# A change to a kernel

A Trainium2 kernel in raw Bass. Each change is traced through the code before it is run; then its result is given, and at the end why.

## The inputs

From the reference program:

~~~python
D_MODEL = 2048
BATCH = 1
SEQ = 512
DEPTH = 2
D_MIX = D_MODEL
N_GROUPS = 4
GROUP_W = D_MIX // N_GROUPS
ROPE_THETA = 500000.0
NORM_EPS = 1e-6
Q_BLOCK = 128
RW_HEAD = 64
RW_HEADS = GROUP_W // RW_HEAD
RW_DECAY_LORA = 32
RW_A_LORA = 32
RW_V_LORA = 32
RW_GN_EPS = 64e-5
RW_COLS = 3 * GROUP_W + RW_DECAY_LORA + RW_A_LORA
ML_HEADS = 4
ML_HEAD = GROUP_W // ML_HEADS
ML_CONV = 4
ML_CHUNK = 64
ML_COLS = 4 * GROUP_W + 2 * ML_HEADS
MLA_HEADS = 4
MLA_V = GROUP_W // MLA_HEADS
MLA_NOPE = 128
MLA_ROPE = 64
MLA_QK = MLA_NOPE + MLA_ROPE
MLA_Q_LORA = 384
MLA_KV_LORA = 256
MLA_COLS = MLA_Q_LORA + MLA_KV_LORA + MLA_ROPE
DA_HEADS = 4
DA_V = GROUP_W // DA_HEADS
DA_QK = DA_V // 2
DA_ROT = DA_QK // 4
DA_COLS = 3 * GROUP_W
IN_WIDTHS = (D_MIX, RW_COLS, ML_COLS, MLA_COLS, DA_COLS)
N_IN = sum(IN_WIDTHS)
kernel_name = 'hybrid_rwkv7_mlstm_mla_diffattn_parallel_heads'
~~~

The reference program's inputs, by name, type and shape:

~~~text
x: float32 [1, 512, 2048]
norm_g: float32 [2, 2048]
w_in: float32 [2, 2048, 7944]
w_out: float32 [2, 2048, 2048]
branch_beta: float32 [2, 4]
rw_mu: float32 [2, 1600]
rw_w0: float32 [2, 512]
rw_w_up: float32 [2, 32, 512]
rw_a0: float32 [2, 512]
rw_a_up: float32 [2, 32, 512]
rw_v0: float32 [1, 512]
rw_v_dn: float32 [1, 512, 32]
rw_v_up: float32 [1, 32, 512]
rw_k_k: float32 [2, 512]
rw_k_a: float32 [2, 512]
rw_r_k: float32 [2, 8, 64]
rw_ln_w: float32 [2, 512]
rw_ln_b: float32 [2, 512]
ml_conv_w: float32 [2, 4, 1024]
ml_conv_b: float32 [2, 1024]
ml_i_b: float32 [2, 4]
ml_f_b: float32 [2, 4]
ml_norm_g: float32 [2, 512]
mla_q_norm_g: float32 [2, 384]
mla_kv_norm_g: float32 [2, 256]
mla_w_q_b: float32 [2, 384, 768]
mla_w_kv_b: float32 [2, 256, 1024]
mla_q_g: float32 [2, 192]
mla_k_g: float32 [2, 192]
da_q_g: float32 [2, 64]
da_k_g: float32 [2, 64]
da_lq1: float32 [2, 64]
da_lk1: float32 [2, 64]
da_lq2: float32 [2, 64]
da_lk2: float32 [2, 64]
da_sub_g: float32 [2, 128]
~~~

## The kernel

This version passes the check below. Parts that the changes do not touch are left out, as marked.

~~~python
from contextlib import ExitStack
import math
import numpy as np
import concourse.bass as bass
from concourse import mybir
BF16 = mybir.dt.bfloat16
F32 = mybir.dt.float32
F32R = mybir.dt.float32r
ALU = mybir.AluOpType
ACT = mybir.ActivationFunctionType
AX = mybir.AxisListType.X
P = 128
D, T, DEPTH = 2048, 512, 2
NT = T // P
KT = D // P
G = 512
EPS = 1e-6
GN_EPS = 64e-5
HEADS = 4
# ... lines 20 to 25 stand in the diff
RW0 = D
RW_COLS = 3 * G + 64
ML0 = RW0 + RW_COLS
MLA0 = ML0 + 4 * G + 8
DA0 = MLA0 + 704
N_IN = DA0 + 3 * G
LANE = 32
PIECES = (
    [[(MLA0, G)]]
    + [[(MLA0 + 512, P + 64), (RW0 + 3 * G, 64), (ML0 + 4 * G, LANE)]]
# ... lines 36 to 55 left out
ALL_STEPS = STEPS + len(OUT)
HI_FIRST, HI_LAST = 2 * KT, STEPS + EARLY + 4
N_RAW, N_SPLIT = 6, 4
SPLIT_AHEAD = STEPS + EARLY + 2
LOADED_AHEAD = SPLIT_AHEAD + N_RAW
STORE_LATER = KT + N_RAW + N_SPLIT - 3
Y_LOADS = STEPS - KT + 3 + N_RAW + N_SPLIT
def tiles_of(g):
    return 3 if g == G_MISC else 4
ROWS_OF_MEAN = (slice(0, 3), slice(3, 4))
PROJ_TILES = [(n, m) for n in range(STEPS) for m in range(tiles_of(n // KT))]
OUT_TILES = [(n, m) for n in range(STEPS, STEPS + EARLY) for m in range(4)]
FILL = dict(
# ... lines 69 to 75 stand in the diff
    da_first=20, da_sums=(14, 10, 10, 10), da_scores=(6, 6, 6, 6), da_half=(15, 17, 17, 17), da_turned=(3, 3, 3, 3),
    da_osq=(3, 4, 3, 3), da_gate=(9, 8, 9, 10))
COLS, _at = {}, 0
for _name, _n in (("rw_mu", 13), ("rw_w0", 4), ("rw_a0", 4), ("rw_v0", 4), ("rw_k_k", 4), ("rw_k_a", 4),
                  ("rw_r_k", 4), ("rw_ln_w", 4), ("rw_ln_b", 4), ("ml_conv_w", 32), ("ml_conv_b", 8),
                  ("ml_norm_g", 4), ("mla_q_norm_g", 3), ("mla_kv_norm_g", 2), ("mla_q_g", 2),
                  ("mla_k_g", 2), ("da_q_g", 1), ("da_k_g", 1), ("da_q_g_swapped", 1), ("da_k_g_swapped", 1), ("da_sub_g", 1), ("norm_g", 16),
                  ("gate_bias", 1), ("lambdas", 4)):
    COLS[_name] = _at
    _at += _n
# ... lines 86 to 88 left out
for _name, _n in (("ident", P), ("ones", P), ("bones", P), ("eps", 2),
                  ("mask_b", P), ("mask_k", P), ("levels", 5 * 64), ("level1", 64), ("reset", T),
                  ("eye64", 64),
# ... lines 92 to 98 left out
RW_CONST = (ALWAYS, CONST["neg"][0])
# ... lines 100 to 103 left out
def constants():
# ... lines 105 to 108 left out
    put("ident", np.eye(P))
# ... lines 110 to 117 left out
    put("levels", np.concatenate([
        (s // (2 * b) == t // (2 * b)) & (s // b % 2 == 1) & (t // b % 2 == 0) for b in LEVELS], 1) * 1.0)
    put("level1", ((t == s + 1) & (s % 2 == 0)) * 1.0)
    put("reset", np.tile((np.arange(T) % RW_CHUNK != 0) * 1.0, (P, 1)))
    put("eye64", (r % 64 == np.arange(64)[None, :]) * 1.0)
# ... lines 123 to 177 left out
def planned():
    left, plan = PROJ_TILES + OUT_TILES, {}
    def place(name, h=0, j=0, through=None):
        if through is None:
            n = FILL[name][h] if isinstance(FILL[name], tuple) else FILL[name]
        else:
            n = sum(step < (through + 1) * KT for step, _ in left)
        plan[name, h, j] = left[:n]
        del left[:n]
        assert name[:3] == "da_" or all(step < STEPS for step, _ in plan[name, h, j]), name
    for k in range(4, KT):
        place("begin", 0, k)
    place("to_misc", through=G_MISC)
    for name in ("la_first", "la_sums", "la_v"):
        place(name)
    for h in range(HEADS):
        for name in ("la_heads", "la_qk", "la_probs", "la_turned"):
            place(name, h)
        if h == 0:
            place("to_z_la", through=G_Z_LA)
        place("la_gate", h)
    place("to_v", through=G_V)
    place("to_k", through=G_K)
    place("rw_first")
    for h in range(4):
        for name in ("rw_lora", "rw_factors", "rw_turned"):
# ... lines 204 to 213 stand in the diff
            place("rw_state", h, j)
        for name in ("rw_state_last", "rw_carried"):
            place(name, h)
        if h == 0:
            place("to_z_rw", through=G_Z_RW)
        place("rw_gate", h)
    place("to_mlo", through=G_MLO)
    place("ml_first")
    for h in range(HEADS):
        for name in ("ml_qk", "ml_s"):
            place(name, h)
        if h == 0:
            place("to_z_ml", through=G_Z_ML)
        for name in ("ml_h", "ml_gate", "ml_rest"):
            place(name, h)
    place("to_dak", through=G_DAK)
    place("to_z_da", through=G_Z_DA)
    place("da_first")
    for h in range(HEADS):
        for name in ("da_sums", "da_scores", "da_half"):
            place(name, h)
        if h == 0:
            place("to_dav", through=G_DAV)
        for name in ("da_turned", "da_osq", "da_gate"):
            place(name, h)
# ... lines 239 to 247 left out
def build(nc, a, out):
    with ExitStack() as ctx:
        def sb(name, shape, dt=F32):
            return ctx.enter_context(nc.sbuf_tensor(name, shape, dt))
        def sem(name):
            return ctx.enter_context(nc.semaphore(name))
# ... lines 254 to 288 left out
        ps = ctx.enter_context(nc.psum_tensor("ps", [P, 4, 512], F32))
# ... lines 290 to 294 left out
        ident, ones, bones = const("ident"), const("ones"), const("bones")
# ... lines 296 to 329 left out
        rw_bonus = rg(T)
        rw_abv = rg(NT, 2, P)
        rw_bnT, rw_ktT, rw_vT = rg(NT, P), rg(NT, P), rg(NT, P)
        rw_gb, rw_gk = rg(8, P), rg(8, P)
        rw_wup, rw_vup = rg(G), rg(G)
        rw_vdn = rg(4, 32)
        rw_z, rw_yo = rg(T), rg(T)
        rw_wl = rg(NCH)
        rw_vmean = rg(NT, 2)
# ... lines 339 to 344 stand in the diff
        rw_st = carve(rw_bn_at, NCH + 1, 64)
        rw_yl, rw_e, rw_vd = rw_kf, rw_w, rw_d
        y_parts = ps[:, 2:4, 256:512].rearrange("p c (i t) -> p c i t", i=NT)
        mask_b = const("mask_b", rw_const, RW_CONST[0])
        mask_k = const("mask_k", rw_const, RW_CONST[0])
        levels = const("levels", rw_const, RW_CONST[0])
        level1 = const("level1", rw_const, RW_CONST[0])
        reset = const("reset", rw_const, RW_CONST[0])
        eye64 = const("eye64", rw_const, RW_CONST[0])
# ... lines 354 to 418 left out
        carry = ones[:, 0:1].to_broadcast([P, T])
# ... lines 420 to 468 left out
        s_rw_turned = sem("rw_turned")
        s_rw_turned_copied = sem("rw_turned_copied")
        s_rw_bonus_sum = sem("rw_bonus_sum")
        s_rw_v_copied = sem("rw_v_copied")
        s_rw_gram = sem("rw_gram")
        s_rw_gram_masked = sem("rw_gram_masked")
        s_rw_xt_first = sem("rw_xt_first")
        s_rw_xt_turned = sem("rw_xt_turned")
        s_rw_x_first = sem("rw_x_first")
# ... lines 478 to 486 stand in the diff
        s_rw_local = sem("rw_local")
        s_rw_local_ready = sem("rw_local_ready")
        s_rw_h_copied = sem("rw_h_copied")
        s_rw_state_mm = sem("rw_state_mm")
        s_rw_state_ready = sem("rw_state_ready")
        s_rw_carried = sem("rw_carried")
        s_rw_y_squared = sem("rw_y_squared")
        s_rw_var = sem("rw_var")
        s_rw_rstd = sem("rw_rstd")
# ... lines 496 to 561 left out
        def steps_of_weights():
            for g, pieces in enumerate(PIECES):
                for k in range(KT):
                    yield "w_in", k, pieces
# ... lines 566 to 568 left out
        widths = [sum(width for _, width in pieces) for _, _, pieces in weight_steps]
        raw_count, raw_target = [0] * N_RAW, []
        for n, (_, _, pieces) in enumerate(weight_steps):
            raw_count[n % N_RAW] += 16 * len(pieces)
            raw_target.append(raw_count[n % N_RAW])
        for layer in range(DEPTH + 1):
# ... lines 575 to 582 left out
            with nc.Block() as block:
                @block.sync
                def _(sp):
                    def store_group(g):
                        for m in range(tiles_of(g)):
                            rows = 2 * LANE if g == G_MISC and m == 2 else P
                            sp.wait_ge(s_proj_copied, tiles_before(g) + m + 1)
                            sp.dma_start(p_dram[4 * g + m, 0:rows], stage[0:rows, m, :]).then_inc(s_stored[m], 16)
# ... lines 591 to 593 left out
                    for at_all in range(tail_base + LOADED_AHEAD if tail else 0, loaded_to):
                        n = at_all % ALL_STEPS
                        source, k, pieces = weight_steps[at_all]
# ... lines 597 to 599 left out
                        part, early = divmod(n - Y_LOADS, 3)
                        if 0 <= part < 4 and early == 0:
                            ks = slice(3 * part, 3 * part + 3)
                            sp.wait_ge(s_split_used, base + STEPS - KT + 3 * part + 3)
                            if part == 0:
                                sp.wait_ge(s_y_kept, 32 * EARLY_K)
                            sp.dma_start(h_hi[:, ks, :].bitcast(F32), y_hi_dram[ks].rearrange("k p t -> p k t")
                                         ).then_inc(s_y_loaded[part], 16)
                            sp.dma_start(h_lo[:, ks, :].bitcast(F32), y_lo_dram[ks].rearrange("k p t -> p k t")
                                         ).then_inc(s_y_loaded[part], 16)
# ... lines 610 to 612 left out
                        for c0, width in pieces:
# ... lines 614 to 618 left out
                def _(pool):
                    for at_all in range(tail_base + SPLIT_AHEAD if tail else 0, split_to):
# ... lines 621 to 623 left out
                        of, n = divmod(at_all, ALL_STEPS)
# ... lines 625 to 627 left out
                        if HI_FIRST <= n < HI_LAST:
                            nc.gpsimd.tensor_scalar(hi, src, 1.0, None, ALU.mult).then_inc(s_hi_split, 1)
                            pool.wait_ge(s_hi_split, of * (HI_LAST - HI_FIRST) + n - HI_FIRST + 1)
                        else:
                            pool.wait_ge(s_hi_by_act, of * by_act + (n + 1 if n < HI_FIRST else n + 1 - (HI_LAST - HI_FIRST)))
                        if n // KT == G_MISC:
                            gates = slice(2 * P, 2 * P + LANE)
# ... lines 635 to 639 left out
                def _(pe):
                    mm, turn = nc.tensor.matmul, nc.tensor.transpose
                    def project(n, m):
# ... lines 643 to 651 left out
                        part = slice(m * P, (m + 1) * P)
                        h1, h2 = h_hi[:, k, :], h_lo[:, k, :]
                        if g in TOKEN_MAJOR:
                            products = ((h1[:, part], w1), (h1[:, part], w2), (h2[:, part], w1))
                        else:
                            products = ((w1[:, part], h1), (w2[:, part], h1), (w1[:, part], h2))
                        rows = slice(0, P)
                        if g == G_MISC and m == 2:
                            both = w1[:, 2 * P:2 * P + 2 * LANE]
                            rows, products = slice(0, 2 * LANE), ((both, h1), (both, h2))
                        for j, (lhsT, rhs) in enumerate(products):
                            if g == 0 and m == 0 and j == 2:
                                pe.wait_ge(s_h_split, k + 1)
                            last = mm(ps_proj[rows, m, :], lhsT, rhs, start=(k == 0 and j == 0),
# ... lines 666 to 693 left out
                    def fill(name, h=0, j=0):
                        for n, m in PLAN[name, h, j]:
                            (project if n < STEPS else out_early)(n, m)
# ... lines 697 to 715 left out
                    for i in range(NT):
                        if not tail:
                            pe.wait_ge(s_x_loaded[i], 16)
                        for k in range(4):
                            last = turn(ps[:, k, i * P:(i + 1) * P], x_tok[:, i, k * P:(k + 1) * P], ident)
# ... lines 721 to 727 left out
                    for k in range(4, KT):
                        pe.wait_ge(s_h_scaled, k - 3)
                        for i in range(NT):
                            last = turn(ps[:, k % 4, i * P:(i + 1) * P], x_tok[:, i, k * P:(k + 1) * P], ident)
# ... lines 732 to 741 left out
                    for half in (slice(0, 64), slice(64, P)):
# ... lines 743 to 758 left out
                    def turn_probs(n, probs, pt, v, h, name):
                        for j in range(NT):
                            for i in range(j, NT):
                                last = turn(ps[:, j, i * P:(i + 1) * P], probs[:, i, j * P:(j + 1) * P], ident)
# ... lines 763 to 769 left out
                    for h in range(HEADS):
# ... lines 771 to 774 left out
                        own = slice(64 * (h % 2), 64 * (h % 2) + 64)
                        other = slice(64 - 64 * (h % 2), P - 64 * (h % 2))
# ... lines 777 to 788 left out
                        for i in range(NT):
                            qs = slice(i * P, (i + 1) * P)
                            last = mm(ps[:, 3, i:i + 1], la_hsq[:, 0, qs], ones[:, 0:1], start=True, stop=True)
                        last.then_inc(s_la_sums, 1)
                        if h % 2 == 0:
                            for half in (slice(0, 64), slice(64, P)):
# ... lines 795 to 798 left out
                        for i in range(NT):
                            qs, ks = slice(i * P, (i + 1) * P), slice(0, (i + 1) * P)
                            mm(ps[:, i, ks], la_q[:, qs], la_k[:, ks], start=True, stop=False)
                        for i, rows, q_pe in ((0, own, la_qp), (1, other, la_qs), (3, own, la_qp), (2, other, la_qs)):
                            qs, ks = slice(i * P, (i + 1) * P), slice(0, (i + 1) * P)
                            mm(ps[:, i, ks], q_pe[rows, qs], la_kp[rows, ks], start=False, stop=False)
                        for i in range(NT):
                            qs = slice(i * P, (i + 1) * P)
# ... lines 807 to 824 left out
                    for hp in range(4):
                        if hp:
                            pe.wait_ge(s_y_ready, 4 + hp)
                        cols = slice(hp * P, (hp + 1) * P)
# ... lines 829 to 838 left out
                        for i in range(NT):
                            turn(ps[:, 0, i * P:(i + 1) * P], rw_ar[:, i, 0, :], ident)
                            turn(ps[:, 1, i * P:(i + 1) * P], rw_bn[:, i * P:(i + 1) * P], ident)
                            turn(ps[:, 2, i * P:(i + 1) * P], rw_kt[:, i * P:(i + 1) * P], ident)
                            last = turn(ps[:, 3, i * P:(i + 1) * P], rw_v[:, hp, 1 + i * P:1 + (i + 1) * P], ident)
# ... lines 844 to 847 left out
                        halves = (slice(0, 64), slice(64, P))
                        for f, factor in enumerate((rw_beta, rw_kappa)):
                            for i in range(NT):
                                for c, chunk in enumerate(halves):
                                    for h, half in enumerate(halves):
                                        last = mm(ps[chunk, 2 * f + h, i * P:(i + 1) * P],
                                                  factor[half, i * P + 64 * c:i * P + 64 * c + 64],
                                                  rw_ar[half, i, :, chunk], start=True, stop=True)
                            last.then_inc(s_rw_gram, 1)
                        fill("rw_gram", hp)
                        pe.wait_ge(s_rw_xt_first, hp + 1)
# ... lines 859 to 922 stand in the diff
                                last = mm(ps[o, 1, i * P:(i + 1) * P], rw_xt[q, 4 + i, :], rw_abv[q, i, 1, :],
                                          start=True, stop=True)
                        last.then_inc(s_rw_pu_mm, 1)
                        fill("rw_pu", hp)
                        pe.wait_ge(s_rw_pu_ready, 2 * hp + 2)
                        quarters = [(c, q, h, half) for c, q in enumerate(halves) for h, half in enumerate(halves)]
                        for i in range(NT):
                            own = slice(i * 64, (i + 1) * 64)
                            for c, q, h, half in quarters:
                                mm(ps[half, 2 + c, own], rw_pu[q, 4 * h + i, 0:64], rw_gb[q, 4 * h + i, 64:P],
                                   start=True, stop=True)
                        for i in range(NT):
                            fed = slice(256 + i * 64, 256 + (i + 1) * 64)
                            for c, q, h, half in quarters:
                                mm(ps[half, 2 + c, fed], rw_vT[q, i, half], rw_gk[q, 4 * h + i, 64:P],
                                   start=(i == 0), stop=False)
                            for c, q, h, half in quarters:
                                mm(ps[half, 2 + c, fed], rw_pu[q, 4 * h + i, 64:P], rw_gb[q, 4 * h + i, 64:P],
                                   start=False, stop=False)
                        fill("rw_outer", hp)
                        for i in range(NT):
# ... lines 944 to 946 left out
                            for c, q, h, half in quarters:
                                mm(ps[half, c, i * P + 64:(i + 1) * P], rw_ktT[q, i, half], rw_vT[q, i, half],
# ... lines 949 to 955 left out
                        for c in range(1, NCH - 1):
                            if c > 1:
                                pe.wait_ge(s_rw_state_ready, (NCH - 2) * hp + c - 1)
                            for h in range(2):
                                half = slice(64 * h, 64 * h + 64)
# ... lines 961 to 967 left out
                        for c in range(1, NCH):
                            fed = slice(256 + c // 2 * 64, 256 + c // 2 * 64 + 64)
                            for h in range(2):
                                half = slice(64 * h, 64 * h + 64)
                                last = mm(ps[half, 2 + c % 2, fed], rw_st[half, c, :],
# ... lines 973 to 1022 left out
                    for h in range(HEADS):
# ... lines 1024 to 1034 left out
                        for f in range(2):
# ... lines 1036 to 1038 left out
                            for i in (2 * f, 2 * f + 1):
                                qs, ks = slice(i * P, (i + 1) * P), slice(0, (i + 1) * P)
                                for m in range(2):
                                    half, b = slice(64 * m, 64 * m + 64), 2 * (i % 2) + m
# ... lines 1043 to 1059 left out
                def _(act):
                    counts = [0]
                    def link(ins):
                        counts[0] += 1
                        ins.then_inc(s_act_order, 1)
                        act.wait_ge(s_act_order, counts[0])
                    def evacuate(g, m):
# ... lines 1067 to 1070 left out
                        if g == G_DAV:
                            nc.scalar.activation(da_v[:, m, :], ps_proj[:, m, :], ACT.Copy).then_inc(s_proj_copied, 1)
# ... lines 1073 to 1075 left out
                        rows = 2 * LANE if g == G_MISC and m == 2 else P
                        nc.scalar.activation(stage[0:rows, m, :], ps_proj[0:rows, m, :], ACT.Copy).then_inc(s_proj_copied, 1)
                    def high_part(at_all):
# ... lines 1079 to 1082 left out
                        nc.scalar.activation(w_hi[:, at_all % N_SPLIT, 0:width], raw[:, at_all % N_RAW, 0:width], ACT.Copy
                                             ).then_inc(s_hi_by_act, 1)
                    def fill(name, h=0, j=0):
                        for n, m in PLAN[name, h, j]:
                            if n < STEPS and n % KT == KT - 1:
                                evacuate(n // KT, m)
                            if m == tiles_of(n // KT if n < STEPS else 0) - 1 and n + N_SPLIT < HI_FIRST:
                                high_part(base + n + N_SPLIT)
# ... lines 1091 to 1100 left out
                    def keep_y(n, tile, yo, z, e):
# ... lines 1102 to 1104 left out
                        if 8 <= n < 12:
                            nc.scalar.activation(e.bitcast(F32R), yo, ACT.Copy).then_inc(s_y_high, 1)
# ... lines 1107 to 1111 left out
                    def rstd(dst, src, n, eps):
                        link(nc.scalar.activation(dst, src, ACT.Ln, scale=1.0 / n, bias=eps))
                        return nc.scalar.activation(dst, dst, ACT.Exp, scale=-0.5)
# ... lines 1115 to 1127 left out
                    def copy_mean(n, tiles):
                        cols = slice(tiles.start * P, tiles.stop * P)
                        act.wait_ge(s_rs_mm, n + 1)
                        nc.scalar.activation(rs_b[:, cols], ps_proj[:, n, cols], ACT.Copy).then_inc(s_rs_ready, 1)
                    def keep_x(c, tiles=slice(0, NT)):
# ... lines 1133 to 1151 left out
                    if not body:
                        for i in range(NT):
                            keep_x(3, slice(i, i + 1))
# ... lines 1155 to 1173 left out
                    for k in range(KT):
# ... lines 1175 to 1177 left out
                        nc.scalar.activation(h_hi[:, k, :], h_whole[:, k % 4, :], ACT.Copy).then_inc(s_h_hi_ready, 1)
# ... lines 1179 to 1183 left out
                    for k in range(3):
                        by_head = a["mla_w_q_b"][layer, k * P:(k + 1) * P, :].rearrange("p (h c) -> p h c", h=HEADS)
                        act.dma_start(la_wq[:, k, :].rearrange("p (h c) -> p h c", h=HEADS), by_head[:, :, 0:P]).then_inc(s_la_loaded, 16)
                        act.dma_start(la_wq_pe[:, k, :].rearrange("p (h c) -> p h c", h=HEADS), by_head[:, :, P:192]).then_inc(s_la_loaded, 16)
# ... lines 1188 to 1204 left out
                    for i in range(NT):
                        act.wait_ge(s_la_v_mm, i + 1)
                        nc.scalar.activation(la_v[:, i, :], ps[:, i, :], ACT.Copy).then_inc(s_la_v_copied, 1)
                    fill("la_v")
                    def copy_turned(n, pt, name):
                        act.wait_ge(s_probs_turned, n + 1)
                        for j in range(NT):
                            nc.scalar.activation(pt[:, j, j * P:T], ps[:, j, j * P:T], ACT.Copy).then_inc(s_probs_t_copied, 1)
                        fill(name, n % HEADS)
                    for h in range(HEADS):
# ... lines 1215 to 1219 left out
                        link(nc.scalar.activation(la_q, ps[:, 0, :], ACT.Copy, scale=col("mla_q_g")))
                        if h % 2 == 0:
                            link(nc.scalar.activation(la_qp, ps[:, 1, :], ACT.Copy, scale=col("mla_q_g", 1)))
                        nc.scalar.activation(la_k, ps[:, 2, :], ACT.Copy, scale=col("mla_k_g")).then_inc(s_la_heads_copied, 1)
# ... lines 1224 to 1274 left out
                    for hp in range(4):
# ... lines 1276 to 1301 left out
                        link(nc.scalar.activation(rw_abv[:, :, 0, 0:64], turned_ar[:, :, 0, :], ACT.Copy))
                        link(nc.scalar.activation(rw_abv[0:64, :, 1, 0:64], turned_ar[64:P, :, 1, :], ACT.Copy))
                        nc.scalar.activation(rw_abv[64:P, :, 1, 0:64], turned_ar[0:64, :, 1, :], ACT.Copy).then_inc(s_rw_turned_copied, 1)
                        nc.scalar.activation(rw_bnT, ps[:, 1, :].rearrange("p (i c) -> p i c", i=NT), ACT.Copy).then_inc(s_rw_turned_copied, 1)
                        nc.scalar.activation(rw_ktT, ps[:, 2, :].rearrange("p (i c) -> p i c", i=NT), ACT.Copy).then_inc(s_rw_turned_copied, 1)
                        fill("rw_turned", hp)
                        fill("rw_gram", hp)
                        act.wait_ge(s_rw_xt_turned, hp + 1)
                        for h in range(2):
                            nc.scalar.activation(rw_x[:, 4 * h:4 * h + 4, :], ps[:, h, 0:256].rearrange("p (i c) -> p i c", i=NT), ACT.Copy).then_inc(s_rw_x_ready, 1)
# ... lines 1312 to 1328 stand in the diff
                        fill("rw_pu", hp)
                        fill("rw_outer", hp)
                        act.wait_ge(s_rw_local, hp + 1)
                        for q in range(2):
                            nc.scalar.activation(rw_st[:, 1 + q:NCH + 1:2, :], ps[:, q, :].rearrange("p (i s c) -> p i s c", i=NT, s=2)[:, :, 1, :], ACT.Copy).then_inc(s_rw_h_copied, 1)
                        fill("rw_local", hp)
                        for c in range(1, NCH - 1):
                            fill("rw_state", hp, c)
                        fill("rw_state_last", hp)
# ... lines 1338 to 1408 left out
                    def load_da_swapped(h):
                        for b in (0, 64):
                            for to, of in ((b, b + 8), (b + 8, b)):
                                act.dma_start(da_sw[to:to + 8], p_dram[4 * G_DAQ + h:4 * G_DAK + h + 1:4, of:of + 8].rearrange("s p t -> p s t")
                                              ).then_inc(s_da_swapped, 16)
                    def square_qk(h):
                        act.wait_ge(s_da_loaded, 32 * (h + 1))
                        link(nc.scalar.activation(da_sq, da_in, ACT.Square))
                        link(nc.scalar.activation(da_g[:, 0, :], da_in[:, 0, :], ACT.Copy, scale=col("da_q_g")))
                        nc.scalar.activation(da_g[:, 1, :], da_in[:, 1, :], ACT.Copy, scale=col("da_k_g")).then_inc(s_da_squared, 1)
# ... lines 1419 to 1465 left out
                def _(dve):
                    counts = [0]
                    v = nc.vector
                    def link(ins):
                        counts[0] += 1
                        ins.then_inc(s_dve_order, 1)
                        dve.wait_ge(s_dve_order, counts[0])
                    MUL, ADD, SUB, MAX, MIN = ALU.mult, ALU.add, ALU.subtract, ALU.max, ALU.min
                    def gate(n, j, z, e, yo, y):
# ... lines 1475 to 1483 left out
                        if n < 8:
                            link(v.tensor_copy(e.bitcast(F32R), yo))
                            v.tensor_tensor(yo.bitcast(F32R), yo, e, SUB).then_inc(s_y_halves, 1)
                    def low_half(n, e, yo):
                        dve.wait_ge(s_y_high, n - 7)
                        v.tensor_tensor(yo.bitcast(F32R), yo, e, SUB).then_inc(s_y_halves, 1)
                    def add_tile(q, i, bank):
# ... lines 1491 to 1494 left out
                        part = x_tok[:, i, (q % 4) * G:(q % 4 + 1) * G]
                        v.tensor_tensor(part, part, bank[:, i, :], ADD).then_inc(s_out_added, 1)
                    if not tail:
                        dve.wait_ge(s_setup, 32)
                        v.tensor_copy(mask_ident, ident).then_inc(s_masks_ready, 1)
                        v.tensor_copy(neg, neg_f32).then_inc(s_masks_ready, 1)
                        dve.wait_ge(s_masks_ready, 2)
                    if body:
# ... lines 1503 to 1506 left out
                        for dst, name in ((half_w0, "rw_w0"), (half_a0, "rw_a0"), (half_v0, "rw_v0"),
                                          (half_ka, "rw_k_a"), (half_ml_g, "ml_norm_g")):
                            link(v.tensor_scalar(dst, par[:, COLS[name]:COLS[name] + 4], 0.5, None, MUL))
# ... lines 1510 to 1513 left out
                    def inverse_root(n, tiles):
# ... lines 1515 to 1519 left out
                        v.tensor_tensor(rs_diag[:, tiles, :], ident[:, None, :].to_broadcast([P, n_tiles, P]), rs_x[:, tiles, None].to_broadcast([P, n_tiles, P]), MUL).then_inc(s_rs_diag, 1)
# ... lines 1521 to 1539 left out
                    for k in range(KT):
# ... lines 1541 to 1543 left out
                        v.tensor_tensor(h_lo[:, k, :], h_whole[:, k % 4, :], h_hi[:, k, :].bitcast(F32), SUB).then_inc(s_h_split, 1)
# ... lines 1545 to 1556 left out
                    link(v.tensor_tensor(neg_lam, lam2[:, 1:2], lam2[:, 0:1], SUB))
# ... lines 1558 to 1562 left out
                    for h in range(HEADS):
                        own = slice(64 * (h % 2), 64 * (h % 2) + 64)
# ... lines 1565 to 1567 left out
                        v.tensor_tensor(la_hsq[own, 0, :], la_hsq[own, 0, :], la_hsq[own, 1, :], ADD).then_inc(s_la_squared, 1)
                        dve.wait_ge(s_la_rs_ready, h + 2)
                        link(v.tensor_tensor(la_kp, la_per, la_rsk, MUL))
                        if h % 2 == 0:
# ... lines 1572 to 1575 left out
                            for lower, upper in ((slice(0, 64), slice(64, P)), (slice(64, P), slice(0, 64))):
# ... lines 1577 to 1590 left out
                    def shift(x, mu, rows_=slice(0, P)):
                        link(v.tensor_tensor(rw_d[rows_, :], x[rows_, 0:T], x[rows_, 1:T + 1], SUB))
# ... lines 1593 to 1599 left out
                    gates, forget = slice(0, 36), slice(32, 36)
# ... lines 1601 to 1605 left out
                    link(v.scalar_tensor_tensor(out=ml_sg[forget, :], in0=ml_gt[forget, :], scalar=0.0, in1=ml_sg[forget, :], op0=MIN, op1=SUB))
                    link(v.tensor_tensor_scan(ml_gt[forget, :], carry[forget, :], ml_sg[forget, :], 0.0, MUL, ADD))
                    heads = slice(0, HEADS)
                    link(v.tensor_copy(ml_sg[heads, :], ml_gt[forget, :]))
                    link(v.tensor_tensor(ml_rows[heads, 1, :], ml_gt[heads, :], ml_sg[heads, :], SUB))
                    link(v.tensor_tensor_scan(ml_rows[heads, 0, :], carry[heads, :], ml_rows[heads, 1, :], 0.0, MUL, MAX))
                    v.scalar_tensor_tensor(out=ml_rows[heads, 1, :], in0=ml_sg[heads, :], scalar=-1.0, in1=ml_rows[heads, 0, :], op0=MUL, op1=SUB).then_inc(s_ml_gates, 1)
                    dve.wait_ge(s_rw_first_loaded, 16 * rw_loads)
                    shift(rw_lora, col("rw_mu", 12), slice(0, 64)).then_inc(s_rw_shifted, 1)
# ... lines 1615 to 1623 left out
                    for hp in range(4):
                        r, k, vv = rw_in[:, 0, 1:T + 1], rw_in[:, 1, 1:T + 1], rw_v[:, hp, 1:T + 1]
                        dve.wait_ge(s_rw_rk_loaded, 32 * (hp + 1))
                        for x, mu in ((rw_in[:, 0, :], col("rw_mu", hp)), (rw_in[:, 1, :], col("rw_mu", 4 + hp))):
                            link(v.tensor_tensor(rw_kf, x[:, 0:T], x[:, 1:T + 1], SUB))
# ... lines 1629 to 1635 left out
                        v.tensor_tensor(rw_cm, rw_c, decay, SUB).then_inc(s_rw_decay, 1)
                        dve.wait_ge(s_rw_decay, hp + 1)
                        if mixes_v:
                            link(v.tensor_tensor(decay, v_first[:, hp, :], vv, SUB))
# ... lines 1640 to 1657 left out
                        last_w = rw_wl[:, :, None].to_broadcast([P, NCH, 64])
# ... lines 1659 to 1662 left out
                        link(v.tensor_reduce(rw_vmean, v_turned, AX, ADD))
                        v.scalar_tensor_tensor(out=rw_vT.rearrange("p i (h c) -> p i h c", h=2), in0=rw_vmean[:, :, :, None].to_broadcast([P, NT, 2, 64]),
                                               scalar=-1.0 / 64, in1=v_turned, op0=MUL, op1=ADD).then_inc(s_rw_v_copied, 1)
                        by_chunk_rows = "p (i c) -> p i c"
                        for f, (dst, mask) in enumerate(((rw_gb, mask_b), (rw_gk, mask_k))):
                            dve.wait_ge(s_rw_gram, 2 * hp + f + 1)
                            for h in range(2):
                                ins = v.tensor_tensor(dst[:, 4 * h:4 * h + 4, :], ps[:, 2 * f + h, :].rearrange(by_chunk_rows, i=NT), mask[:, None, :].to_broadcast([P, NT, P]), MUL)
                                if f and h:
                                    ins.then_inc(s_rw_gram_masked, 1)
# ... lines 1673 to 1693 stand in the diff
                        chunks_ar = rw_ar[:, :, 1, :].rearrange("p i (c t) -> p c i t", c=2)
                        link(v.tensor_tensor(chunks_ar, chunks_ar, ps[:, 2:4, 0:256].rearrange("p c (i t) -> p c i t", i=NT), ADD))
                        link(v.tensor_tensor(rw_wli, eye64[:, None, :].to_broadcast([P, NCH, 64]), last_w, MUL))
                        dve.wait_ge(s_rw_h_copied, 2 * hp + 2)
                        for q in range(2):
                            ins = v.tensor_tensor(rw_gt[:, q:NCH:2, :], rw_wli[:, q:NCH:2, :], ps[:, q, :].rearrange("p (i s c) -> p i s c", i=NT, s=2)[:, :, 0, :], ADD)
                            if q:
                                ins.then_inc(s_rw_local_ready, 1)
                            else:
                                link(ins)
                        for c in range(1, NCH - 1):
                            dve.wait_ge(s_rw_state_mm, (NCH - 2) * hp + c)
                            for h in range(2):
                                half = slice(64 * h, 64 * h + 64)
# ... lines 1708 to 1735 left out
                    for h in range(HEADS):
                        ml_m, ml_nf = ml_mn[:, h % 2, 0, :], ml_mn[:, h % 2, 1, :]
                        dve.wait_ge(s_ml_rows_loaded, 16 * (h + 1))
                        for i in range(NT):
                            ins = v.scalar_tensor_tensor(out=ml_w[:, i, i * P:T], in0=ml_m[:, i * P:T], scalar=ml_ucol[:, i, h:h + 1], in1=late[:, 0:T - i * P], op0=SUB, op1=MAX)
# ... lines 1741 to 1773 left out
                    def split_y(k, y):
                        link(v.tensor_copy(h_hi[:, k, :], y))
                        v.tensor_tensor(h_lo[:, k, :], y, h_hi[:, k, :].bitcast(F32), SUB).then_inc(s_y_split, 1)
                    def fill(name, h=0, j=0):
                        for n, i in PLAN[name, h, j]:
                            if n >= STEPS:
                                q, _, _, _, last_k = OUT[n - STEPS]
                                if last_k:
                                    if q == 0 and i == 0:
                                        dve.wait_ge(s_x_prefetched, 16)
                                    add_tile(q, i, ps_proj)
# ... lines 1785 to 1788 left out
                    for h in range(HEADS):
# ... lines 1790 to 1793 left out
                        link(v.tensor_tensor(da_g, da_g, cos_da[:, None, :].to_broadcast([P, 2, T]), MUL))
# ... lines 1795 to 1798 left out
                        for f in range(2):
# ... lines 1800 to 1806 left out
                            for i in (2 * f, 2 * f + 1):
                                b, ks = 2 * (i % 2), slice(0, (i + 1) * P)
# ... lines 1809 to 1844 left out
~~~

## The check

Each version is built for the chip and then run in the instruction-level simulator with its race detector on. The run must end, and the outputs must be finite and agree with the reference within bounds. A version can fail by a data race, a semaphore race, a deadlock, NaN or inf, wrong values, a read of memory that it has not written, or a refusal by the build. The simulator fills memory that was never written with NaN and refuses most reads of bytes that still belong to an earlier tile.

## Change 1, to the kernel above

~~~diff
--- before.py
+++ after.py
@@ -20,6 +20,8 @@
 RW_CHUNK = 64
 NCH = T // RW_CHUNK
 LEVELS = (2, 4, 8, 16, 32)
+STEPS_OF_X = 6 * len(LEVELS) - 3
+ACROSS = ((slice(0, 64), slice(64, 128)), (slice(64, 128), slice(0, 64)))
 MASKED = -1e30
 VAR_MIN = 1e-36
 Z0 = 0
@@ -69,7 +71,7 @@
     begin=4, la_first=36, la_sums=18, la_v=4, la_heads=(7, 7, 7, 7), la_qk=(18, 11, 13, 11),
     la_probs=(13, 13, 13, 13), la_turned=(3, 3, 3, 3), la_gate=(4, 4, 4, 4),
     rw_first=8, rw_lora=(13, 11, 11, 11), rw_factors=(26, 28, 28, 28), rw_turned=(5, 5, 5, 5),
-    rw_gram=(4, 4, 4, 4), rw_x=(2, 2, 2, 2), rw_level=(1, 1, 1, 1), rw_step=(1, 1, 1, 1), rw_levels=(1, 1, 1, 1),
+    rw_gram=(4, 4, 4, 4), rw_x=(2, 2, 2, 2), rw_first_level=(2, 2, 2, 2), rw_level=(3, 3, 3, 3), rw_levels=(2, 2, 2, 2),
     rw_pu=(2, 2, 2, 2), rw_local=(4, 4, 4, 4), rw_outer=(1, 1, 1, 1), rw_state=(1, 1, 1, 1), rw_state_last=(0, 0, 0, 0),
     rw_carried=(3, 3, 3, 3), rw_gate=(13, 14, 13, 12),
     ml_first=25, ml_qk=(19, 6, 13, 13), ml_s=(8, 8, 8, 8), ml_h=(3, 3, 3, 3), ml_gate=(0, 0, 9, 0), ml_rest=(22, 15, 6, 12),
@@ -204,10 +206,9 @@
             place(name, h)
         for name in ("rw_gram", "rw_x"):
             place(name, h)
-        for j in range(len(LEVELS)):
+        place("rw_first_level", h)
+        for j in range(len(LEVELS) - 1):
             place("rw_level", h, j)
-            if j < len(LEVELS) - 1:
-                place("rw_step", h, j)
         for name in ("rw_levels", "rw_pu", "rw_outer", "rw_local"):
             place(name, h)
         for j in range(1, NCH - 1):
@@ -339,6 +340,8 @@
         ml_early = rg.at
         r2 = Region(reused)
         rw_xt, rw_x, rw_y, rw_pu = r2(8, 64), r2(8, 64), r2(8, 64), r2(8, P)
+        rw_r, rw_rx = r2(8, 64), r2(8, P)
+        rw_rt, rw_xt_level = rw_rx[:, :, 0:64], rw_rx[:, :, 64:P]
         assert r2.at <= reused + 3 * T + 5 * T
         rw_gt = rw_beta.rearrange("p (c k) -> p c k", c=NCH)
         rw_wli = rw_kappa.rearrange("p (c k) -> p c k", c=NCH)
@@ -478,9 +481,8 @@
         s_rw_x_ready = sem("rw_x_ready")
         s_rw_levelled = sem("rw_levelled")
         s_rw_level_masked = sem("rw_level_masked")
-        s_rw_x_mm = sem("rw_x_mm")
         s_rw_xt_mm = sem("rw_xt_mm")
-        s_rw_x_stepped = sem("rw_x_stepped")
+        s_rw_r_copied = sem("rw_r_copied")
         s_rw_xt_stepped = sem("rw_xt_stepped")
         s_rw_pu_mm = sem("rw_pu_mm")
         s_rw_pu_ready = sem("rw_pu_ready")
@@ -859,64 +861,56 @@
                         swapped = ((halves[0], halves[1]), (halves[1], halves[0]))
                         for i in range(NT):
                             for q in halves:
-                                mm(ps[q, 0, i * 64:(i + 1) * 64], rw_xt[q, i, :], ident[q, q], start=True, stop=True)
+                                mm(ps[q, 0, i * 64:(i + 1) * 64], rw_xt_level[q, i, :], ident[q, q], start=True, stop=True)
                         for i in range(NT):
                             for q in halves:
-                                last = mm(ps[q, 1, i * 64:(i + 1) * 64], rw_xt[q, 4 + i, :], ident[q, q], start=True, stop=True)
+                                last = mm(ps[q, 1, i * 64:(i + 1) * 64], rw_xt_level[q, 4 + i, :], ident[q, q], start=True, stop=True)
                         last.then_inc(s_rw_xt_turned, 1)
                         pe.wait_ge(s_rw_gram_masked, hp + 1)
                         for i in range(NT):
                             own = slice(i * 64, (i + 1) * 64)
                             for q, o in swapped:
                                 mm(ps[q, 2, own], rw_gk[q, i, 0:64], rw_vT[q, i, 0:64], start=True, stop=True)
-                                mm(ps[o, 3, 256 + i * 64:256 + (i + 1) * 64], rw_gk[q, 4 + i, 0:64], rw_vT[q, i, 64:P],
+                                last = mm(ps[o, 3, 256 + i * 64:256 + (i + 1) * 64], rw_gk[q, 4 + i, 0:64], rw_vT[q, i, 64:P],
                                    start=True, stop=True)
-                        for i in range(NT):
-                            for q, o in swapped:
-                                last = mm(ps[o, 3, i * 64:(i + 1) * 64], ident[q, q], rw_xt[q, 4 + i, :],
-                                          start=True, stop=True)
                         last.then_inc(s_rw_x_first, 1)
                         fill("rw_x", hp)
-                        pe.wait_ge(s_rw_x_ready, 5 * hp + 5)
                         n_levels = len(LEVELS)
-                        for lv in range(n_levels):
-                            if lv:
-                                pe.wait_ge(s_rw_x_stepped, (n_levels - 1) * hp + lv)
+                        def step_r(rt, by):
                             for i in range(NT):
                                 own = slice(i * 64, (i + 1) * 64)
                                 for q, o in swapped:
-                                    mm(ps[q, 0, own], rw_gb[q, i, 0:64], rw_x[q, i, :], start=True, stop=True)
-                                    last = mm(ps[o, 1, own], rw_gb[q, 4 + i, 0:64], rw_x[q, 4 + i, :],
-                                              start=True, stop=True)
+                                    mm(ps[q, 0, own], rt[q, i, 0:64], by[q, i, :], start=True, stop=True)
+                                    last = mm(ps[o, 1, own], rt[q, 4 + i, 0:64], by[q, 4 + i, :], start=True, stop=True)
                             last.then_inc(s_rw_levelled, 1)
-                            if lv:
-                                for i in range(NT):
-                                    own = slice(i * 64, (i + 1) * 64)
-                                    for q, o in swapped:
-                                        mm(ps[q, 2, own], rw_x[q, i, :], ident[q, q], start=True, stop=True)
-                                        last = mm(ps[o, 3, own], rw_x[q, 4 + i, :], ident[q, q], start=True, stop=True)
-                                last.then_inc(s_rw_xt_mm, 1)
-                            fill("rw_level", hp, lv)
+                        pe.wait_ge(s_rw_x_ready, 4 * hp + 2)
+                        step_r(rw_gb, rw_x)
+                        pe.wait_ge(s_rw_x_ready, 4 * hp + 4)
+                        for i in range(NT):
+                            own = slice(i * P, i * P + 64)
+                            for q, o in swapped:
+                                mm(ps[q, 2, own], rw_x[q, i, :], rw_gb[q, i, 0:64], start=True, stop=True)
+                                last = mm(ps[o, 3, own], rw_x[q, 4 + i, :], rw_gb[q, 4 + i, 0:64], start=True, stop=True)
+                        last.then_inc(s_rw_xt_mm, 1)
+                        fill("rw_first_level", hp)
+                        for lv in range(n_levels):
                             pe.wait_ge(s_rw_level_masked, n_levels * hp + lv + 1)
-                            if lv:
-                                pe.wait_ge(s_rw_xt_stepped, n_levels * hp + lv)
+                            pe.wait_ge(s_rw_xt_stepped, STEPS_OF_X * hp + (6 * lv if lv else 3))
                             if lv < n_levels - 1:
-                                for i in range(NT):
-                                    fed = slice(256 + i * 64, 256 + (i + 1) * 64)
-                                    for q, o in swapped:
-                                        mm(ps[q, 0, fed], rw_xt[q, i, :], rw_y[q, i, :], start=True, stop=True)
-                                        last = mm(ps[o, 1, fed], rw_xt[q, 4 + i, :], rw_y[q, 4 + i, :],
-                                                  start=True, stop=True)
-                                last.then_inc(s_rw_x_mm, 1)
-                                fill("rw_step", hp, lv)
-                        for i in range(NT):
-                            own = slice(i * 64, (i + 1) * 64)
-                            for q, o in swapped:
-                                mm(ps[q, 2, own], rw_y[q, i, :], rw_xt[q, i, :], start=True, stop=True)
-                                last = mm(ps[q, 3, own], rw_y[q, 4 + i, :], rw_xt[q, 4 + i, :], start=True, stop=True)
-                        last.then_inc(s_rw_xt_mm, 1)
+                                step_r(rw_rt, rw_y)
+                            if 0 < lv < n_levels - 1:
+                                pe.wait_ge(s_rw_xt_stepped, STEPS_OF_X * hp + 6 * lv + 3)
+                            of = 0 if lv < n_levels - 2 else 64
+                            for i in range(NT):
+                                own = slice(i * P + of, (i + 1) * P)
+                                for q, o in swapped:
+                                    mm(ps[q, 2, own], rw_y[q, i, :], rw_rx[q, i, of:P], start=True, stop=True)
+                                    last = mm(ps[o, 3, own], rw_y[q, 4 + i, :], rw_rx[q, 4 + i, of:P], start=True, stop=True)
+                            last.then_inc(s_rw_xt_mm, 1)
+                            if lv < n_levels - 1:
+                                fill("rw_level", hp, lv)
                         fill("rw_levels", hp)
-                        pe.wait_ge(s_rw_xt_stepped, n_levels * (hp + 1))
+                        pe.wait_ge(s_rw_xt_stepped, STEPS_OF_X * (hp + 1))
                         for i in range(NT):
                             for q, o in swapped:
                                 mm(ps[q, 0, i * P:(i + 1) * P], rw_xt[q, i, :], rw_abv[q, i, 0, :], start=True, stop=True)
@@ -1312,17 +1306,15 @@
                         act.wait_ge(s_rw_x_first, hp + 1)
                         for h in range(2):
                             nc.scalar.activation(rw_abv[:, :, h, 64:P], ps[:, 2 + h, 256 * h:256 * h + 256].rearrange("p (i c) -> p i c", i=NT), ACT.Copy).then_inc(s_rw_x_ready, 1)
-                        nc.scalar.activation(rw_xt[:, 4:8, :], ps[:, 3, 0:256].rearrange("p (i c) -> p i c", i=NT), ACT.Copy).then_inc(s_rw_x_ready, 1)
                         fill("rw_x", hp)
-                        n_levels = len(LEVELS)
-                        for lv in range(n_levels):
-                            if lv:
-                                act.wait_ge(s_rw_xt_mm, n_levels * hp + lv)
-                                xt = rw_xt.rearrange("p (h i) c -> p h (i c)", h=2)
-                                nc.scalar.activation(xt, ps[:, 2:4, 0:256], ACT.Copy).then_inc(s_rw_xt_stepped, 1)
+                        act.wait_ge(s_rw_levelled, len(LEVELS) * hp + 1)
+                        pieces = "p (i c) -> p i c"
+                        nc.scalar.activation(rw_r[:, 0:4, :], ps[:, 0, 0:256].rearrange(pieces, i=NT), ACT.Copy).then_inc(s_rw_r_copied, 1)
+                        for to, of in ACROSS:
+                            nc.scalar.activation(rw_r[to, 4:8, :], ps[of, 1, 0:256].rearrange(pieces, i=NT), ACT.Copy).then_inc(s_rw_r_copied, 1)
+                        fill("rw_first_level", hp)
+                        for lv in range(len(LEVELS) - 1):
                             fill("rw_level", hp, lv)
-                            if lv < n_levels - 1:
-                                fill("rw_step", hp, lv)
                         fill("rw_levels", hp)
                         act.wait_ge(s_rw_pu_mm, hp + 1)
                         nc.scalar.activation(rw_pu[:, 0:4, :], ps[:, 0, :].rearrange("p (i c) -> p i c", i=NT), ACT.Copy).then_inc(s_rw_pu_ready, 1)
@@ -1673,21 +1665,39 @@
                                 else:
                                     link(ins)
                             if f == 0:
-                                link(v.tensor_tensor(rw_xt, rw_gb[:, :, 0:64], level1[:, None, :].to_broadcast([P, 8, 64]), MUL))
-                                v.tensor_tensor(rw_xt, eye64[:, None, :].to_broadcast([P, 8, 64]), rw_xt, SUB).then_inc(s_rw_xt_first, 1)
+                                link(v.tensor_tensor(rw_xt_level, rw_gb[:, :, 0:64], level1[:, None, :].to_broadcast([P, 8, 64]), MUL))
+                                v.tensor_tensor(rw_xt_level, eye64[:, None, :].to_broadcast([P, 8, 64]), rw_xt_level, SUB).then_inc(s_rw_xt_first, 1)
                         n_levels = len(LEVELS)
-                        for lv in range(n_levels):
-                            level_mask = levels[:, lv * 64:(lv + 1) * 64]
-                            dve.wait_ge(s_rw_levelled, n_levels * hp + lv + 1)
-                            by_head = "p (h i) c -> p h i c"
-                            v.tensor_tensor(rw_y.rearrange(by_head, h=2), ps[:, 0:2, 0:256].rearrange("p h (i c) -> p h i c", i=NT), level_mask[:, None, None, :].to_broadcast([P, 2, NT, 64]), MUL).then_inc(s_rw_level_masked, 1)
-                            if lv < n_levels - 1:
-                                dve.wait_ge(s_rw_x_mm, (n_levels - 1) * hp + lv + 1)
-                                x = rw_x.rearrange("p (h i) c -> p h (i c)", h=2)
-                                v.tensor_tensor(x, x, ps[:, 0:2, 256:512], SUB).then_inc(s_rw_x_stepped, 1)
-                        dve.wait_ge(s_rw_xt_mm, n_levels * (hp + 1))
-                        xt = rw_xt.rearrange("p (h i) c -> p h (i c)", h=2)
-                        v.tensor_tensor(xt, xt, ps[:, 2:4, 0:256], SUB).then_inc(s_rw_xt_stepped, 1)
+                        pieces = "p (i c) -> p i c"
+                        r_products = [ps[:, h, 0:256].rearrange(pieces, i=NT) for h in range(2)]
+                        x_products = [ps[:, 2 + h, :].rearrange(pieces, i=NT) for h in range(2)]
+                        def mask_of(lv, n):
+                            return levels[:, None, lv * 64:(lv + 1) * 64].to_broadcast([P, n, 64])
+                        def step(dst, part):
+                            v.tensor_tensor(dst[:, 0:4, :], dst[:, 0:4, :], x_products[0][:, :, part], SUB).then_inc(s_rw_xt_stepped, 1)
+                            for to, of in ACROSS:
+                                v.tensor_tensor(dst[to, 4:8, :], dst[to, 4:8, :], x_products[1][of, :, part], SUB).then_inc(s_rw_xt_stepped, 1)
+                        r_part, x_part = slice(0, 64), slice(64, P)
+                        dve.wait_ge(s_rw_xt_mm, (n_levels + 1) * hp + 1)
+                        v.tensor_copy(rw_rt[:, 0:4, :], x_products[0][:, :, r_part]).then_inc(s_rw_xt_stepped, 1)
+                        for to, of in ACROSS:
+                            v.tensor_copy(rw_rt[to, 4:8, :], x_products[1][of, :, r_part]).then_inc(s_rw_xt_stepped, 1)
+                        dve.wait_ge(s_rw_r_copied, 3 * (hp + 1))
+                        v.tensor_tensor(rw_y, rw_r, mask_of(0, 8), MUL).then_inc(s_rw_level_masked, 1)
+                        for lv in range(n_levels - 1):
+                            dve.wait_ge(s_rw_levelled, n_levels * hp + lv + 2)
+                            link(v.tensor_tensor(rw_r[:, 0:4, :], rw_r[:, 0:4, :], r_products[0], SUB))
+                            for to, of in ACROSS:
+                                link(v.tensor_tensor(rw_r[to, 4:8, :], rw_r[to, 4:8, :], r_products[1][of], SUB))
+                            dve.wait_ge(s_rw_xt_mm, (n_levels + 1) * hp + lv + 2)
+                            v.tensor_tensor(rw_y, rw_r, mask_of(lv + 1, 8), MUL).then_inc(s_rw_level_masked, 1)
+                            if lv < n_levels - 2:
+                                step(rw_rt, r_part)
+                            step(rw_xt_level, x_part)
+                        dve.wait_ge(s_rw_xt_mm, (n_levels + 1) * (hp + 1))
+                        v.tensor_tensor(rw_xt[:, 0:4, :], rw_xt_level[:, 0:4, :], x_products[0][:, :, x_part], SUB).then_inc(s_rw_xt_stepped, 1)
+                        for of, to in ACROSS:
+                            v.tensor_tensor(rw_xt[to, 4:8, :], rw_xt_level[of, 4:8, :], x_products[1][to, :, x_part], SUB).then_inc(s_rw_xt_stepped, 1)
                         dve.wait_ge(s_rw_pu_mm, hp + 1)
                         v.tensor_copy(rw_pu[:, 4:8, :], ps[:, 1, :].rearrange("p (i c) -> p i c", i=NT)).then_inc(s_rw_pu_ready, 1)
                         dve.wait_ge(s_rw_local, hp + 1)
~~~

### Trace

1. The diff, in order.
 - New constants `STEPS_OF_X = 27` and `ACROSS`.
 - `FILL` and `planned()` drop `rw_step`, add `rw_first_level`, and raise the counts.
 - Region `r2` gains `rw_r` (8,64) and `rw_rx` (8,128), viewed as `rw_rt` and `rw_xt_level`.
 - Semaphores `s_rw_x_mm` and `s_rw_x_stepped` go; `s_rw_r_copied` comes.
 - The PE level loop now updates R, R^T and X^T, in `ps` banks 0 to 3.
 - ACT loses its copy of `rw_xt` and gains three copies into `rw_r`.
 - DVE gets a new loop over `rw_r`, `rw_y`, `rw_rt`, `rw_xt_level` and a final `rw_xt`.

2. Fill plan. Per pair the old count is 5 + 4 + 1 = 10 tiles (`rw_level`, `rw_step`, `rw_levels`). The new one is 2 + 4*3 + 2 = 16, so four pairs take 24 more. The later `place("to_...", through=...)` calls compute what is left, and `to_z_da` still ends on its group before the da part unless the ml fills run past it. PE and ACT call the names in the same order: `rw_x`, `rw_first_level`, four `rw_level`, `rw_levels`, `rw_pu`. The group order is left out, so the assert cannot be summed; nothing printed shows a breach.

3. Space. `r2` held 3*512 + 1024 = 2560 words. Adding 512 and 1024 gives 4096, and the limit is `3 * T + 5 * T` = 4096. The assert holds with equality. The tenants of words 2560 to 4095 are in left-out lines. `rw_xt_level` (3072 to 4095) is written by DVE after `s_rw_gram`, as `rw_xt` at offset 0 was before. PE raises that semaphore after its transposes and Gram products, so earlier PE reads are over. The printed lines give no conflicting later reader.

4. Counts of `s_rw_xt_stepped` per pair: 3 copies into `rw_rt`; for lv 0, 1, 2 three for `rw_rt` and three for `rw_xt_level`; for lv 3 three; at the end three. 3 + 18 + 3 + 3 = 27 = `STEPS_OF_X`. PE waits 3 at lv 0. At lv 1 it waits 6 (`rw_rt` stepped), then 9 (`rw_xt_level` stepped); at lv 2, 12 then 15; at lv 3, 18 then 21; at lv 4, 24, which is the lv 3 step of X^T. Every wait names the right update, and all increments come from one FIFO engine.

5. Other counts. `s_rw_levelled`: one plus lv 0 to 3 = 5; ACT waits 5hp+1, DVE 5hp+2 to 5hp+5. `s_rw_xt_mm`: one plus five = 6; DVE waits 6hp+1, then +2 to +5, then 6(hp+1). `s_rw_level_masked`: 1 + 4 = 5; PE waits +1 to +5. `s_rw_x_ready`: two for `rw_x` and two for `rw_abv` = 4; PE waits 4hp+2, then 4hp+4. `s_rw_r_copied`: 3. All agree.

6. Could the engines wait in a ring? Pair 0: PE turns X^T, ACT makes `rw_x`, PE does `step_r`, then R^T; ACT copies R; DVE copies R^T after `xt_mm` 1, waits `r_copied` 3, masks `rw_y`; PE at lv 0 needs masked 1 and stepped 3. DVE lv 0 then needs levelled 2 and `xt_mm` 2, both issued by PE without anything from DVE in between at lv 0. At lv 1 PE needs masked 2 and stepped 6, then 9; DVE gives them in that order with no wait between. No ring forms.

7. PSUM. Does PE write a bank that another engine reads? `step_r` on banks 0 and 1 starts after `x_ready` +2, so ACT has left them; ACT may still read banks 2 and 3 for `rw_abv`, and the R^T product waits for +4. ACT's R copies read 0 and 1 while PE writes 2 and 3. At lv 0, `step_r` rewrites 0 and 1 after masked 1, which DVE raises after `r_copied` 3. At lv 1, PE writes 0 and 1 after masked 2, following DVE's linked R subtractions, while DVE reads 2 and 3; bank 2 and 3 writes await 9. At lv 4 the wait of 24 covers all reads. Writes from row tiles 0 and 64 into one bank land in different quadrants, which the Trainium skill's PSUM page treats as separate. Closed.

8. SBUF hazards. The rewrite of `rw_y` at DVE lv follows `xt_mm` lv+2, which ends PE's last reading of the old `rw_y`. The same wait covers `rw_rt` and `rw_xt_level`. DVE's own read-after-write, which the Trainium skill's VectorE page says DRAIN does not secure: the R steps use `link`; `rw_rt` and `rw_xt_level` are reread only after a PE product that had waited for their steps (6, 9, ..., 24). `rw_r` for the next pair is written by ACT only after a new `levelled`, which PE raises after having waited for the last mask.

9. Unwritten reads? `rw_rt` gets slots 0:4 whole, and 4:8 in two halves, before the wait of 3. `rw_r` is filled alike by ACT. `rw_xt_level` is written whole before `s_rw_xt_first`. The final `rw_xt` is written whole, before the wait of 27 that precedes its first use. None.

10. Algebra. With A = gb^T, R = A X and y = mask(R), X' = X − Xy gives R' = R − Ry. `mm(rw_rt, rw_y)` is R y; `mm(rw_y, rw_rx)` gives y^T R^T and y^T X^T in columns 0:64 and 64:128, matching `r_part` and `x_part`. At lv 3 `of` = 64 and DVE skips `rw_rt`; lv 4 has no `step_r`, so R^T is not missed. Mask lv+1 meets the R of lv+1.

11. Halves of the second head. Products land in `ps[o, ...]`, crossed. ACT and DVE bring them back by `to, of`, so `rw_r`, `rw_y`, `rw_rt` and `rw_xt_level` are straight. The consumer `mm(ps[o, 1, ...], rw_xt[q, 4 + i, :], rw_abv[q, i, 1, :])` needs a crossed X^T, since `rw_abv` for head 1 is crossed. The last loop unpacks `for of, to`, writes `rw_xt[to]` from `rw_xt_level[of]` minus `x_products[1][to]`; the product at `to` is of the chunk at `of`. The crossing is right.

12. Legality. The crossed `tensor_tensor` takes one SBUF and one PSUM input, so the different-quadrant refusal for two SBUF inputs on the VectorE page does not apply. PSUM is used as one input only, outputs are fp32 in SBUF, and each matmul has at most 128 columns in one bank.

13. No fault was found. The riskiest new access is DVE's rewriting of `rw_xt_level` between PE products, closed by `pe.wait_ge(s_rw_xt_stepped, STEPS_OF_X * hp + 6 * lv + 3)` and, at lv 4, by 24. What stays open is the unseen layout of the reused region. The forecast is a pass.

Verdict before the run: it passes the check (chance of passing: 77 in 100).

### Result

The version passed the check.

## Why change 1 passed

A near version failed with a data race:

~~~text
PsumBankConflict: PSUM bank conflict (core 0): Activation READ(ps) and the earlier DVE READ(ps) both use PSUM bank 4, partitions 0-31, and nothing orders them: the earlier instruction is DVE instruction #198 and engine Activation is only synchronized with DVE instructions through #197.
Prior Instruction I-10137 : DVE TensorTensor wait:S[rw_levelled]>=1 out=[dt.float32@arena_set+6343:[[24528, 128], [1, 256]]] in=[dt.float32@ps_set:[[2048, 128], [1, 256]], dt.float32@arena_set+256:[[24528, 128], [0, 4], [1, 64]]] op=AluOpType.mult  update:S[rw_level_masked]++1
[cut]
~~~

From that version to this one (the hunks that bear on the fault; one other is left out):

~~~diff
--- before.py
+++ after.py
@@ -895,5 +895,5 @@
                         fill("rw_first_level", hp)
                         for lv in range(n_levels):
-                            pe.wait_ge(s_rw_level_masked, (n_levels + 2) * hp + lv + 3)
+                            pe.wait_ge(s_rw_level_masked, n_levels * hp + lv + 1)
                             pe.wait_ge(s_rw_xt_stepped, STEPS_OF_X * hp + (6 * lv if lv else 3))
                             if lv < n_levels - 1:
@@ -1672,15 +1672,11 @@
                         r_products = [ps[:, h, 0:256].rearrange(pieces, i=NT) for h in range(2)]
                         x_products = [ps[:, 2 + h, :].rearrange(pieces, i=NT) for h in range(2)]
-                        def mask_of(lv, rows, n):
-                            return levels[rows, None, lv * 64:(lv + 1) * 64].to_broadcast([rows.stop - rows.start, n, 64])
+                        def mask_of(lv, n):
+                            return levels[:, None, lv * 64:(lv + 1) * 64].to_broadcast([P, n, 64])
                         def step(dst, part):
                             v.tensor_tensor(dst[:, 0:4, :], dst[:, 0:4, :], x_products[0][:, :, part], SUB).then_inc(s_rw_xt_stepped, 1)
                             for to, of in ACROSS:
                                 v.tensor_tensor(dst[to, 4:8, :], dst[to, 4:8, :], x_products[1][of, :, part], SUB).then_inc(s_rw_xt_stepped, 1)
-                        whole, r_part, x_part = slice(0, P), slice(0, 64), slice(64, P)
-                        dve.wait_ge(s_rw_levelled, n_levels * hp + 1)
-                        v.tensor_tensor(rw_y[:, 0:4, :], r_products[0], mask_of(0, whole, NT), MUL).then_inc(s_rw_level_masked, 1)
-                        for to, of in ACROSS:
-                            v.tensor_tensor(rw_y[to, 4:8, :], r_products[1][of], mask_of(0, of, NT), MUL).then_inc(s_rw_level_masked, 1)
+                        r_part, x_part = slice(0, 64), slice(64, P)
                         dve.wait_ge(s_rw_xt_mm, (n_levels + 1) * hp + 1)
                         v.tensor_copy(rw_rt[:, 0:4, :], x_products[0][:, :, r_part]).then_inc(s_rw_xt_stepped, 1)
@@ -1688,4 +1684,5 @@
                             v.tensor_copy(rw_rt[to, 4:8, :], x_products[1][of, :, r_part]).then_inc(s_rw_xt_stepped, 1)
                         dve.wait_ge(s_rw_r_copied, 3 * (hp + 1))
+                        v.tensor_tensor(rw_y, rw_r, mask_of(0, 8), MUL).then_inc(s_rw_level_masked, 1)
                         for lv in range(n_levels - 1):
                             dve.wait_ge(s_rw_levelled, n_levels * hp + lv + 2)
~~~

The easiest place to break is the first R product. PE writes it to `ps[:, 0]` and `ps[:, 1]`, and ACT copies it into `rw_r` once `s_rw_levelled` is met.

In the near version DVE masked the same product straight from `r_products` under its own wait on `s_rw_levelled`. Both engines were then released by one PE increment, with nothing between them. The message names the DVE `TensorTensor` with `wait:S[rw_levelled]>=1`, updating `rw_level_masked`, against an Activation read of `ps` in bank 4, partitions 0-31. The ACT instruction is cut; likely it is the copy into `rw_r`.

Here that PSUM read is gone. `dve.wait_ge(s_rw_r_copied, 3 * (hp + 1))` precedes `v.tensor_tensor(rw_y, rw_r, mask_of(0, 8), MUL)`, which reads only SBUF after ACT's three copies. DVE next reads `r_products` after `s_rw_levelled` reaches 5hp+2. PE raises that only after mask 1, so after ACT has left the banks. While ACT reads banks 0 and 1 of `ps`, DVE reads 2 and 3. Three mask increments became one, and PE's wait fell from 7hp + lv + 3 to 5hp + lv + 1.

The rule, from the message and the PSUM skill page: two engines on one bank and quadrant need an order, even for two reads.

On a chip. No chip run of this version is shown, and a pass in the simulator leaves that open.

The trace in hindsight. The forecast was right. Steps 6 and 7 decided it: "waits `r_copied` 3, masks `rw_y`" gives the order, though no step asked whether ACT and DVE both read the first R product, and step 13 named another access as riskiest.

Step 3, "after its transposes and Gram products, so earlier PE reads are over", is false: `s_rw_gram` rises twice a pair, and DVE's first wait, 2hp + 1, covers only the `rw_beta` half.

Step 7, "which the Trainium skill's PSUM page treats as separate", is too strong: for different row tiles that page also quotes AWS that they cannot access the same bank at once.

Steps 2 and 3 rested on left-out lines (group order, tenants of the reused region); the pass settles the first, since the assert held, and the second for the simulator only.

To carry over. When a change has one engine copy a PSUM result to SBUF and another consume it, check whether both still read that bank after the same semaphore; two reads need an order too, so the consumer should wait on the copy, then read the bank or the copy.
